# A change to a kernel

A Trainium2 kernel in raw Bass. Each change is traced through the code before it is run; then its result is given, and at the end why.

## The inputs

From the reference program:

~~~python
D_MODEL = 1024
BATCH = 1
SEQ = 512
DEPTH = 1
HEAD_DIM = 64
ATTN_SCALE = HEAD_DIM ** -0.5
SWA_Q_HEADS = 8
SWA_KV_HEADS = 2
SWA_GROUP = SWA_Q_HEADS // SWA_KV_HEADS
SWA_WINDOW = 128
SWA_BLOCK = 128
MOBA_HEADS = 8
MOBA_BLOCK = 256
MOBA_TOPK = 3
MOBA_Q_CHUNK = 32
NUM_BUCKETS = 32
MAX_EXACT = NUM_BUCKETS // 2
MAX_DISTANCE = 2048
N_ATTN_HEADS = SWA_Q_HEADS + MOBA_HEADS
SWA_Q_W = SWA_Q_HEADS * HEAD_DIM
SWA_KV_W = SWA_KV_HEADS * HEAD_DIM
MOBA_W = MOBA_HEADS * HEAD_DIM
N_BRANCHES = 2
IN_WIDTHS = (SWA_Q_W, SWA_KV_W, SWA_KV_W, MOBA_W, MOBA_W, MOBA_W, D_MODEL, D_MODEL)
IN_TOTAL = SWA_Q_W + 2 * SWA_KV_W + 3 * MOBA_W + N_BRANCHES * D_MODEL
D_FF = 4 * D_MODEL
N_MOD = 6
RMS_EPS = 1e-6
DEPTH_2 = 2
CHUNK = 64
N_A = DEPTH_2 // 2
N_B = DEPTH_2 - N_A
CONV_WIDTH = 3
N_HEADS = 16
HEAD_DIM_2 = D_MODEL // N_HEADS
D_FF_2 = -(-8 * D_MODEL // (3 * 256)) * 256
Q_BLOCK = 128
LN_EPS = 1e-5
DEEPNORM_ALPHA = (2.0 * DEPTH_2) ** 0.25
def setup_inputs(seed=0):
    out = dict(first_inputs(seed))
    for name, value in second_inputs(seed + 1).items():
        if name != "x":
            out[name + "_2"] = value
    return out
def setup_inputs(seed=0):
    import zlib
    import numpy as np
    out = dict(_drawn_inputs(seed))
    spreads = {}
    factors = {'norm1_g': 8.0,
     'norm2_g': 3.367,
     'attn_sinks': 64.0,
     'final_g': 2.922,
     'b_ada_2': 4.093,
     'w_ada_kv_2': 2.913,
     'b_ada_kv_2': 8.0,
     'w_k_2': 5.517,
     'w_f_2': 8.0,
     'b_f_2': 8.0,
     'attn_w_q_2': 5.52}
    for name, (base, spread) in spreads.items():
        noise = np.random.default_rng([zlib.crc32(name.encode()), seed]).standard_normal(out[name].shape)
        drawn = base * np.exp(spread * noise) if base else spread * noise
        out[name] = __import__('jax').numpy.asarray(drawn.astype(out[name].dtype))
    for name, factor in factors.items():
        out[name] = (out[name] * factor).astype(out[name].dtype)
    return out
~~~

## The kernel

This version passes the check below. Parts that the changes do not touch are left out, as marked.

~~~python
import math
from contextlib import ExitStack
import numpy as np
import concourse.bass as bass
from concourse import mybir
F = mybir.dt.float32
R = mybir.dt.float32r
ALU = mybir.AluOpType
ACT = mybir.ActivationFunctionType
P = 128
T = 512
D = 1024
KT = D // P
# ... lines 14 to 19 left out
NW = 2
# ... lines 21 to 40 left out
def constants():
# ... lines 42 to 44 left out
    c[:, C_ONE:C_ONE + P] = 1.0 / D
    j = np.arange(T)
    c[:, C_MASK:C_MASK + T] = np.where(384 + i[:, None] - j[None, :] >= 0, 0.0, NEG)
    c[:, C_HEAD:C_HEAD + 16] = (i[:, None] % 32 == np.arange(16)[None, :])
    hot = np.zeros((33, 1024), np.float32)
    for col, dist, ok in [(m, 511 - m, 511 - m >= 0) for m in range(640)] + \
# ... lines 51 to 56 stand in the diff
    def up(self, *event, by=1):
        self.n += by
        return self.also(*event, by=by)
    def also(self, *event, by=1):
        assert self.at.setdefault(event, self.n) == self.n, event
# ... lines 62 to 65 left out
    def wait_ge(self, signal, *event):
        if self.counting:
            return
        value = signal.at[event]
        if value > self.met.get(signal.sem.name, 0):
            self.met[signal.sem.name] = value
            self.eng.wait_ge(signal.sem, value)
# ... lines 73 to 79 left out
SLOTS = []
# ... lines 81 to 121 left out
AT_FOX = len(SLOTS)
# ... lines 123 to 125 left out
AT_O = len(SLOTS)
for _g in range(4):
# ... lines 128 to 134 stand in the diff
LEAD = {"causal": [8, 8, 8, 9, 10, 11, 12, 12], "swa": [10, 11, 12, 12, 12, 13]}
NORM = {"causal": 1, "swa": 0}
# ... lines 137 to 142 left out
    kind, slot = job
# ... lines 144 to 155 left out
def attention_steps(kinds, jobs, quota, first):
    steps, pieces = [], []
    n_heads = len(kinds)
# ... lines 159 to 192 left out
    steps.append(("norm", 0))
    fill(1)
    for g in (0, 1):
        steps.append(("t", 0, g))
        fill(1)
    for n, kind in enumerate(kinds):
        nxt = n + 1 < n_heads
        seq = SEQ[kind]
        extra = max(0, quota[n] - len(seq))
# ... lines 202 to 207 stand in the diff
                steps.append((step[1], n + 1, int(step[2])))
# ... lines 209 to 214 stand in the diff
    return steps
JOBS1 = [("qb0", 3), ("qb1", 4), ("k1", 5), ("v1", 6), ("k0", 7), ("v0", 8), ("g0", 9), ("g1", 10)]
STEPS1 = attention_steps(["swa"] * 8 + ["causal"] * 8, JOBS1, [8] * 16, 4)
JOBS2 = [(f"f{w}{g}", AT_FOX + 2 * g + (w == "v")) for g in (1, 2, 3) for w in "kv"] + [("o", AT_O)]
STEPS2 = attention_steps(["causal"] * 16, JOBS2, [8] * 12 + [3] * 4, AT_FOX + 3)
ADA = []
def plan_ada(name, row0, nrows, col0, which):
    ADA.extend((name, row0 + r, col0 + r // P, which) for r in range(0, nrows, 256))
plan_ada("ada_t", 0, 2048, 0, 0)
ADA_STREAM = len(ADA)
# ... lines 225 to 252 left out
FIRST_ADA = [_j + 4 * _w for _j in range(4) for _w in range(2)]
for _j in FIRST_ADA:
    ADA_BUF[_j] = ("start", _j)
def build(nc, a, out_t, scratch):
    with ExitStack() as ctx:
        names = [0]
# ... lines 259 to 265 stand in the diff
        WL = sb(ctx, [NW, 2048], R)
        H_t = sb(ctx, [2, KT, T], R)
        csb = [sb(ctx, [D], F) for _ in range(2)]
        vec = sb(ctx, [NV], F)
        mods = sb(ctx, [160], F)
        cst = sb(ctx, [2 * P + 16], F)
        cols = sb(ctx, [64], F)
        stat = sb(ctx, [2, 5, 4], F)
        small = sb(ctx, [32], F)
        wfr = sb(ctx, [P], F)
        ada_mem, norm_mem = {}, {}
# ... lines 277 to 279 left out
        with ExitStack() as ph:
            ada_mem["start"] = [sb(ph, [2048], F)[:, :] for _ in range(8)]
            norm_mem["n1"] = norm_memory(ph)
            tb33 = sb(ph, [16], F)
            hot = sb(ph, [1024], F)
            rrow = sb(ph, [1024], F)
# ... lines 286 to 344 left out
        col4 = cols[:, 56:64]
        X = [x_t[:, k, :] for k in range(KT)]
# ... lines 347 to 352 stand in the diff
        sp_b = [xf[:, 0:1280], xf[:, 1280:2560]]
        bias_b = [xf[:, 2560:3072], xf[:, 3072:3584]]
        vt_b = X[7]
# ... lines 356 to 418 left out
        def signals(text):
            return [Signal(ctx.enter_context(nc.semaphore(n))) for n in text.split()]
        mm, = signals("matmul_group_done")
# ... lines 422 to 424 left out
        c_in = signals("c_landed c2_landed")
        x_in = signals("x0_landed x1_landed xr0_landed xr1_landed")
        cst_in, vec_in, sink_in, bf_in, tab_in, hot_in, wf_in = signals(
            "consts_landed vecs_landed sinks_landed bf_landed table_landed hot_landed wf_landed")
        rows_out, skew_a, skew_b, keep_out, keep_in, out_done = signals(
            "bias_rows_stored skew0_stored skew1_stored x_kept x_back out_stored")
        mask_in, = signals("mask_landed")
        bias_in = signals("bias0_landed bias1_landed")
        w_hi, w_lo_d, w_lo_p = signals("weight_hi weight_lo_by_dve weight_lo_by_pool")
# ... lines 434 to 447 stand in the diff
            for e in () if on.counting else engines:
                on.wait_ge(ends[e, s], "end", s)
        ends = {}
        def at_end(e, s, signal):
            ends[e, s] = signal
            signal.also("end", s)
        def program_pe(pe, on):
            slot, freed = [0], {}
            def take(kind, w, r0, c0):
                n = slot[0]
                assert SLOTS[n] == (kind, w, r0, c0), (n, SLOTS[n], kind, w, r0, c0)
                slot[0] += 1
                return n
            def claim(b):
                for signal, event in freed.pop(b, ()):
                    on.wait_ge(signal, *event)
            def mm3(o, wh, wl, xh, xl, first, last):
                pe.matmul(o, wh, xh, start=first, stop=False)
# ... lines 466 to 472 stand in the diff
                for s in range(nslots):
                    n = take("A", w, r0 + 512 * s, c0)
# ... lines 475 to 485 left out
                    ks = range(4 * s, 4 * s + 4)
# ... lines 487 to 506 left out
                            ins.then_inc(mm.sem, mm.up("slot", n))
# ... lines 508 to 514 left out
            def norm_finish(site, layer, acc, rs_last):
# ... lines 516 to 519 left out
                if layer:
                    on.wait_ge(p_sum, "dsum", site, 7)
# ... lines 522 to 533 left out
                for i, c in enumerate(blocks):
                    on.wait_ge(d_norm, site, "diag", i)
                    ins = pe.matmul(r[:, c], ones, m["rs"][:, c], start=True, stop=True)
                ins.then_inc(mm.sem, mm.up(site, "rs"))
                freed[5] = [(d_norm, (site, rs_last, 7))]
            def score(st, h, i, bank):
                hd = heads[st][h]
                k0, _, N = score_span(hd, i)
                tok, kr = blocks[i], slice(k0, k0 + N)
# ... lines 543 to 548 stand in the diff
                    on.wait_ge(p_zero, "zero", st, hd["zero"])
                o = psum[bank][:, 0:N]
                pe.matmul(o, hd["q"][0][:, tok], hd["k"][0][:, kr], start=True, stop=False)
                pe.matmul(o, hd["q"][1][:, tok], hd["k"][0][:, kr], start=False, stop=False)
                ins = pe.matmul(o, hd["q"][0][:, tok], hd["k"][1][:, kr], start=False, stop=st == 1)
                if st == 2:
                    on.wait_ge(p_fox, "af", h)
                    on.wait_ge(a_gate, "bf")
# ... lines 557 to 559 left out
            def transposes(st, h, g, bank):
                hd = heads[st][h]
                claim(bank)
                for n, (i, col) in enumerate(group_blocks(hd["kind"], g)):
                    if i == 3:
                        on.wait_ge(a_exp, "scaled", st, h, 3)
                    else:
                        on.wait_ge(d_soft, "scaled", st, h, i)
# ... lines 568 to 570 left out
            def weighted(st, h, j):
# ... lines 572 to 584 left out
                pe.matmul(o, vl, ph, start=False, stop=j == 3, skip_group_check=True).then_inc(mm.sem, mm.up("sum", st, h, j))
# ... lines 586 to 597 left out
            def job_unit(name, n, i, u, bank, site):
                hi, lo = slot_view(WH, n), slot_view(WL, n)
                if u == 0:
                    slot_lo(on, n)
                    claim(bank)
                if name[-2:-1] == "v" and name != "kva":
# ... lines 604 to 613 stand in the diff
                    ins.then_inc(mm.sem, mm.up("job", n, i))
                    freed[bank] = job_frees(name, i)
                    if i == 1:
                        mm.also("slot", n)
# ... lines 618 to 634 left out
            def attention(st, site, tiles_done, turns_done):
                tile, turn, scored = [tiles_done], [turns_done], [0]
                for step in stage_steps[st]:
                    what = step[0]
# ... lines 639 to 649 left out
                    elif what == "score":
                        score(st, step[1], step[2], scored[0] % 2)
                        scored[0] += 1
                    elif what == "t":
                        transposes(st, step[1], step[2], 2 + turn[0] % 2)
                        turn[0] += 1
                    elif what == "v":
                        weighted(st, step[1], step[2])
# ... lines 658 to 667 stand in the diff
            for c in range(3):
                take("B", "w_in", 0, 256 * c)
# ... lines 670 to 676 stand in the diff
            claim(2)
            on.wait_ge(a_evac, "vt")
# ... lines 679 to 681 left out
            freed[2] = [(d_lo, ("va", 0))]
            attention(1, "h1", 6, 1)
            at_end("pe", 1, mm)
# ... lines 685 to 723 left out
            def ffn2(l, site, AC, h, spare):
                def act_of(n):
                    return lambda k: (AC[n % 2][:, 0, k % 4, :], AC[n % 2][:, 1, k % 4, :], [(d_lo, ("act2", l, n, k % 4))])
                for f in range(5):
                    if f == 4:
# ... lines 729 to 743 left out
                        order = [4, 5, 6, 7, 0, 1, 2, 3]
# ... lines 745 to 835 left out
        def turned_free(on, st, h, g):
            if h:
                last = {"causal": g, "swa": 2 * g + 1}[heads[st][h - 1]["kind"]]
                if last < 4:
                    on.wait_ge(mm, "sum", st, h - 1, last)
# ... lines 841 to 848 left out
        HALVES = {s: [(f"h{s[1]}", k) for k in range(KT)] for s in ("n1", "n2", "n3", "n4", "n6")}
# ... lines 850 to 852 left out
        def norm_buffers(site):
            m = norm_mem[site]
            return list(m["sq"]) + ([] if site in ("n1", "n2") else [m["acc"]])
        def chunks():
            return [(n, i) for n in range(6) for i in range(2 if n == 4 else 4)]
        HIDDEN = {c: at for at, c in enumerate(chunks())}
        def program_act(act, on):
            slot = [0]
            def convert(n):
                on.wait_ge(raw_in[n % NRAW], "landed", n)
                if n >= NW:
                    on.wait_ge(mm, "slot", n - NW)
                act.activation(WH[:, n % NW, :], raw[:, n % NRAW, :], ACT.Copy).then_inc(w_hi.sem, w_hi.up("slot", n))
# ... lines 866 to 872 stand in the diff
                    slot[0] += 1
                    if slot[0] < len(SLOTS) and slot[0] not in PIECED:
                        convert(slot[0])
            def square(site, k, signal, *event):
# ... lines 877 to 883 left out
                act.activation(dst, X[k], ACT.Square).then_inc(a_norm.sem, a_norm.up(site, "sq", k))
            def root(site, layer, eps):
                v, q = col4[:, 0:4], psum[3]
                on.wait_ge(mm, site, "sums")
                if layer:
                    act.activation(col4[:, 4:8], q[:, 4:8], ACT.Square).then_inc(a_norm.sem, a_norm.up(site, "squared"))
                    on.wait_ge(d_norm, site, "var")
                    act.activation(v, v, ACT.Sqrt, bias=eps).then_inc(a_norm.sem, a_norm.up(site, "root"))
                else:
                    act.activation(v, q[:, 0:4], ACT.Sqrt, bias=eps).then_inc(a_norm.sem, a_norm.up(site, "root"))
            def shift(site, spare):
                on.wait_ge(mm, site, "shift")
                act.activation(norm_mem[site]["s"], psum[spare][:, :], ACT.Copy, scale=8.0).then_inc(
                    a_norm.sem, a_norm.up(site, "shift"))
            def modulate(site, name, k, src, A, B, fold, dst):
                bufs, order = norm_buffers(site), HALVES[site]
                at = order.index((name, k))
                b = bufs[at % len(bufs)]
# ... lines 902 to 908 stand in the diff
                if name in H_FREE:
                    on.wait_ge(mm, H_FREE[name])
                act.activation(dst[0][:, k, :], b, ACT.Copy).then_inc(a_hi.sem, a_hi.up(name, k))
            def next_piece(k):
                if slot[0] + 1 in PIECED and 1 <= k <= 4:
                    piece(slot[0] + 1, k - 1)
            def normed(site, name, A, B, fold, src=None):
                for k in range(KT):
                    modulate(site, name, k, src[k % 2] if src else X[k], A, B, fold, HALVES_OF.get(name, HH))
                    if name != "h5":
                        next_piece(k)
            def queries(name, t, bank, *event):
                on.wait_ge(mm, *event)
                act.activation(of_queries(name)[:, 0, t, :], psum[bank][:, :], ACT.Copy, scale=QSCALE).then_inc(
                    a_hi.sem, a_hi.up(name, t))
            def keys(name, bank, n, i):
                on.wait_ge(mm, "job", n, i)
                for k, src, hi, lo in halves_of_keys(name, bank, i):
                    act.activation(hi, src, ACT.Copy).then_inc(a_hi.sem, a_hi.up(name, k))
            def evacuate(name, n, i, bank):
                if name[0] == "q":
                    queries(name[:2], 2 * int(name[2]) + i, bank, "job", n, i)
                elif name[0] == "g":
                    k = 2 * int(name[1]) + i
                    on.wait_ge(mm, "job", n, i)
                    act.activation(sg_b[k], psum[bank][:, :], ACT.Copy).then_inc(a_evac.sem, a_evac.up("gate", k))
                elif name[-2] == "k":
                    kv_free(on, name)
                    keys(name, bank, n, i)
                else:
                    kv_free(on, name)
                    on.wait_ge(mm, "job", n, i)
                    src, hi, lo = places_of_values(name, bank, i)
                    act.activation(hi, src, ACT.Copy).then_inc(a_hi.sem, a_hi.up(name, i))
            def exponentials(st, h, i):
                mx, neg, sm, es, rs = stats(h)
# ... lines 945 to 947 left out
                if i == 3 and heads[st][h]["sink"] is not None:
                    on.wait_ge(sink_in, "landed")
                    act.activation(es, neg, ACT.Exp, bias=heads[st][h]["sink"]).then_inc(a_exp.sem, a_exp.up("sink", st, h))
            def attention(st, tiles_done, turns_done):
                tile, turn = tiles_done, turns_done
                for step in stage_steps[st]:
                    what = step[0]
# ... lines 955 to 964 left out
                    elif what == "norm":
                        h = step[1]
                        on.wait_ge(a_exp, "exp", st, h, 3)
                        on.wait_ge(d_soft, "recip", st, h)
                        act.activation(prob(st, h, 3), prob(st, h, 3), ACT.Copy, scale=stats(h)[4][:, 3:4]).then_inc(
                            a_exp.sem, a_exp.up("scaled", st, h, 3))
                    elif what == "t":
                        h, g = step[1:]
                        src, hi, lo = weights_turned(st, h, g, 2 + turn % 2)
                        turn += 1
# ... lines 975 to 981 stand in the diff
                        on.wait_ge(mm, "sum", st, h, 3)
# ... lines 983 to 1007 stand in the diff
            on.wait_ge(d_norm, "n1", "times", 7)
            act.activation(vt_b, psum[7][:, :], ACT.Copy).then_inc(a_evac.sem, a_evac.up("vt"))
            on.wait_ge(mm, "vt")
            act.activation(v_view(KV1[0])[:, 0, :, 0:P], psum[2][:, :].rearrange("p (t n) -> p t n", t=4), ACT.Copy).then_inc(
                a_hi.sem, a_hi.up("va", 0))
            attention(1, 6, 1)
            at_end("act", 1, a_hi)
            def merged(k):
                on.wait_ge(p_ew, "merged", k)
                act.activation(MG[:, 0, k, :], m_b[k % 4], ACT.Copy).then_inc(a_hi.sem, a_hi.up("mg", k))
            for hf in range(2):
                if hf:
                    take(2)
                    for i in range(4):
                        on.wait_ge(mm, "ga", 1, i)
                        on.wait_ge(d_evac, "yb", 0, i)
                        act.activation(sg_b[i], psum[i][:, :], ACT.Sigmoid).then_inc(a_evac.sem, a_evac.up("ga", 1, i))
                else:
                    for i in range(4):
                        on.wait_ge(a_evac, "gate", i)
                        act.activation(sg_b[i], sg_b[i], ACT.Sigmoid).then_inc(a_evac.sem, a_evac.up("ga", 0, i))
                take(1)
                take(2)
                for i in range(4):
                    on.wait_ge(mm, "gb", hf, i)
                    on.wait_ge(d_evac, "ya", hf, i)
                    act.activation(sg_b[i], psum[i][:, :], ACT.Sigmoid).then_inc(a_evac.sem, a_evac.up("gb", hf, i))
# ... lines 1035 to 1061 left out
                        a_norm.sem, a_norm.up("silu", 1))
# ... lines 1063 to 1095 left out
            def ffn2(l, site, AC, spare, g_b, f_b):
                def gates(n, width, bank0):
                    for i in range(width):
                        at = HIDDEN[n, i]
# ... lines 1100 to 1195 left out
            for k in range(KT):
                on.wait_ge(d_norm, "n7", "times", k)
                act.activation(X[k], X[k], ACT.Identity, bias=b[:, k:k + 1], scale=g[:, k:k + 1]).then_inc(
                    a_norm.sem, a_norm.up("n7", "scaled", k))
        def program_dve(dve, on):
            slot = [0]
            def convert(n):
                on.wait_ge(w_hi, "slot", n)
                dve.tensor_tensor(WL[:, n % NW, :], raw[:, n % NRAW, :], WH[:, n % NW, :].bitcast(F), ALU.subtract).then_inc(
                    w_lo_d.sem, w_lo_d.up("slot", n))
            def ada_sum(j):
# ... lines 1207 to 1215 stand in the diff
                for _ in range(count):
                    n = slot[0]
                    slot[0] += 1
                    if n + 1 < len(SLOTS) and n + 1 not in PIECED:
                        convert(n + 1)
                    for j in ADA_SUMS.get(n, ()):
                        ada_sum(j)
            def silu(which, *parts):
                on.wait_ge(a_norm, "silu", which)
                w = D // len(parts)
                for i, b in enumerate(parts):
                    c = csb[which][:, w * i:w * (i + 1)]
                    ins = dve.tensor_tensor(c, c, b[:, 0:w], ALU.mult)
                ins.then_inc(d_ada.sem, d_ada.up("silu", which))
            def mod_bias(col0, n, vcol):
                on.wait_ge(d_ada, "sum", ada_columns(col0, n)[-1])
                on.wait_ge(vec_in, "landed")
                dve.tensor_tensor(mods[:, col0:col0 + n], mods[:, col0:col0 + n], vec[:, vcol:vcol + n], ALU.add).then_inc(
                    d_cols.sem, d_cols.up("mod", col0))
            def fold(name, A, B, v_shift, v_scale, g, b, *mod):
                on.wait_ge(d_cols, "mod", *mod)
                dve.scalar_tensor_tensor(out=A, in0=mod8(v_scale), scalar=1.0, in1=g, op0=ALU.add, op1=ALU.mult)
                if b is None:
                    dve.tensor_copy(B, mod8(v_shift)).then_inc(d_cols.sem, d_cols.up("fold", name))
                    return
                dve.scalar_tensor_tensor(out=B, in0=mod8(v_scale), scalar=1.0, in1=b, op0=ALU.add, op1=ALU.mult).then_inc(
                    d_cols.sem, d_cols.up("scale", name))
# ... lines 1243 to 1254 left out
            def add(site, k):
                m = norm_mem[site]
                on.wait_ge(a_norm, site, "sq", k)
                if k > 1:
                    on.wait_ge(d_norm, "acc", site, k - 1)
                dve.tensor_tensor(m["acc"], m["acc"], m["sq"][(k - 1) % 2], ALU.add).then_inc(
                    d_norm.sem, d_norm.up("acc", site, k))
# ... lines 1262 to 1267 left out
            def diagonal(site, layer):
                v, dg = col4[:, 0:4], norm_mem[site]["rs"]
                if layer:
                    on.wait_ge(a_norm, site, "squared")
                    dve.tensor_tensor(v, psum[3][:, 0:4], col4[:, 4:8], ALU.subtract).then_inc(
                        d_norm.sem, d_norm.up(site, "var"))
                on.wait_ge(a_norm, site, "root")
                dve.reciprocal(v, v).then_inc(d_norm.sem, d_norm.up(site, "recip"))
                on.wait_ge(d_norm, site, "recip")
                on.wait_ge(cst_in, "landed")
                for i, c in enumerate(blocks):
                    dve.tensor_scalar(dg[:, c], ident, v[:, i:i + 1], float(D), ALU.mult, ALU.mult).then_inc(
                        d_norm.sem, d_norm.up(site, "diag", i))
            def low(site, name, k):
                bufs, order = norm_buffers(site), HALVES[site]
                b, dst = bufs[order.index((name, k)) % len(bufs)], HALVES_OF.get(name, HH)
                on.wait_ge(a_hi, name, k)
                dve.tensor_tensor(dst[1][:, k, :], b, dst[0][:, k, :].bitcast(F), ALU.subtract).then_inc(
                    d_lo.sem, d_lo.up(name, k))
# ... lines 1287 to 1301 left out
                        d_norm.sem, d_norm.up(site, "times", k))
# ... lines 1303 to 1317 left out
            def evacuate(name, i, bank):
                if name[0] == "q":
                    queries(name[:2], 2 * int(name[2]) + i, bank)
                elif name[0] == "g":
                    pass
                elif name[-2] == "k":
                    keys(name, bank, i)
                else:
                    src, hi, lo = places_of_values(name, bank, i)
                    low_half(lo, src, hi, name, i)
            def score(st, h, i, bank):
                hd = heads[st][h]
                mx, neg, sm, es, rs = stats(h)
# ... lines 1331 to 1345 left out
            def normalise(st, h):
                mx, neg, sm, es, rs = stats(h)
                if heads[st][h]["sink"] is not None:
                    on.wait_ge(a_exp, "sink", st, h)
                    dve.tensor_tensor(sm, sm, es, ALU.add).then_inc(d_soft.sem, d_soft.up("total", st, h))
                    on.wait_ge(d_soft, "total", st, h)
                on.wait_ge(a_exp, "exp", st, h, 3)
                dve.reciprocal(rs, sm).then_inc(d_soft.sem, d_soft.up("recip", st, h))
                on.wait_ge(d_soft, "recip", st, h)
                for i in range(3):
                    dve.tensor_scalar(prob(st, h, i), prob(st, h, i), rs[:, i:i + 1], 1.0, ALU.mult, ALU.mult).then_inc(
                        d_soft.sem, d_soft.up("scaled", st, h, i))
            def attention(st, tiles_done, turns_done):
                tile, turn, scored = tiles_done, turns_done, 0
                for step in stage_steps[st]:
                    what = step[0]
# ... lines 1362 to 1367 left out
                    elif what == "score":
                        score(st, step[1], step[2], scored % 2)
                        scored += 1
                    elif what == "norm":
                        normalise(st, step[1])
                    elif what == "t":
                        h, g = step[1:]
# ... lines 1375 to 1381 stand in the diff
                        low_half(hd["q"][1][r, :], psum[4 + h % 2][r, :], hd["q"][0][r, :], "out", st, h)
            for i, v in enumerate((0.0, RMS_EPS, LN_EPS)):
# ... lines 1384 to 1397 stand in the diff
                on.wait_ge(d_ada, "sum", 4 + j)
                dve.tensor_tensor(cB[:, s], mods[:, s], vec[:, s], ALU.add)
                dve.tensor_tensor(mods[:, r], mods[:, r], vec[:, r], ALU.add).then_inc(d_cols.sem, d_cols.up("mod", "scale", j))
# ... lines 1401 to 1420 stand in the diff
            low_half(vv[:, 1, :, 0:P], psum[2][:, :].rearrange("p (t n) -> p t n", t=4), vv[:, 0, :, 0:P], "va", 0)
            attention(1, 6, 1)
            at_end("dve", 1, d_lo)
            def merged(k):
                low_half(MG[:, 1, k, :], m_b[k % 4], MG[:, 0, k, :], "mg", k)
            for hf in range(2):
# ... lines 1427 to 1429 left out
                for i in range(4):
                    on.wait_ge(a_evac, "ga", hf, i)
# ... lines 1432 to 1434 left out
                    dve.tensor_tensor(m_b[i], psum[4 + i][:, :], sg_b[i], ALU.mult).then_inc(
                        d_evac.sem, d_evac.up("ya", hf, i))
                take(2)
                take(1)
                for i in range(4):
                    on.wait_ge(a_evac, "gb", hf, i)
                    on.wait_ge(mm, "yb", hf, i)
                    if hf or i >= 2:
                        on.wait_ge(p_ew, "merged", 4 * hf + i - 2)
                    dve.tensor_tensor(y_b[i % 2], psum[4 + i][:, :], sg_b[i], ALU.mult).then_inc(
                        d_evac.sem, d_evac.up("yb", hf, i))
# ... lines 1446 to 1538 left out
            def ffn2(l, site, AC, f_b, mod, x_before, before):
                V = 6 + 6 * l
                def ups(n, width, bank0):
                    for i in range(width):
                        at = HIDDEN[n, i]
# ... lines 1544 to 1549 left out
                            d_evac.sem, d_evac.up("up", l, n, i))
# ... lines 1551 to 1560 left out
                for f in range(5):
                    if f == 4:
# ... lines 1563 to 1565 left out
                        order = [4, 5, 6, 7, 0, 1, 2, 3]
# ... lines 1567 to 1658 left out
        def program_pool(pool, on):
            slot = [0]
            def piece(n, c):
                s = slice(512 * c, 512 * c + 512)
                on.wait_ge(w_hi, "slot", n, c)
                pool.tensor_tensor(WL[:, n % NW, s], raw[:, n % NRAW, s], WH[:, n % NW, s].bitcast(F), ALU.subtract).then_inc(
                    w_lo_p.sem, w_lo_p.up("slot", n, c))
                if c == 3:
                    w_lo_p.also("slot", n)
            def take(count):
                for _ in range(count):
                    n = slot[0]
                    slot[0] += 1
                    if AT_BRANCH <= n < AT_MLP:
                        for j in ADA_LOADS.get(n, ()):
                            ada_load(j)
            def ada_load(j):
                name, row = ADA[j][0], ADA[j][1]
                if j >= ADA_STREAM + 2:
                    on.wait_ge(d_ada, "sum", j - 2)
                signal = ada_landed(j)
                pool.dma_start(ada_buffer(j).rearrange("p (a k) -> p a k", a=2),
                               a[name][row:row + 256, :].rearrange("(a p) k -> p a k", p=P)).then_inc(
                    signal.sem, signal.up("landed", j, by=16))
# ... lines 1683 to 1699 left out
            def start(st, h):
# ... lines 1701 to 1713 left out
                on.wait_ge(a_gate, "bf")
                on.wait_ge(p_fox, "ones of BF")
                pool.tensor_scalar(AFr[h % 2][:, :], AF, hmask[:, h:h + 1], 1.0, ALU.mult, ALU.mult).then_inc(
                    p_fox.sem, p_fox.up("af", h))
                if h == 1:
                    kv_free(on, "fk1")
                    on.wait_ge(p_fox, "af", 1)
                    for v in zero_places(KV2[1]):
                        ins = pool.memset(v, 0.0)
                    ins.then_inc(p_zero.sem, p_zero.up("zero", 2, 1))
                    on.wait_ge(p_zero, "zero", 2, 1)
            def attention(st):
                for step in stage_steps[st]:
                    what = step[0]
                    if what == "take":
                        slot[0] += 1
                    elif what == "piece":
                        piece(step[1], step[2])
                    elif what == "start":
# ... lines 1733 to 1735 left out
            pool.dma_start(vec[:, :], a["vecs"]).then_inc(vec_in.sem, vec_in.up("landed", by=16))
            pool.dma_start(small[:, 0:8], a["sinks"]).then_inc(sink_in.sem, sink_in.up("landed", by=16))
# ... lines 1738 to 1745 stand in the diff
                ins.then_inc(p_zero.sem, p_zero.up("zero", 1, i))
            on.wait_ge(p_zero, "zero", 1, 1)
            take(3)
            attention(1)
            at_end("pool", 1, w_lo_p)
            stage_end(on, 1, "pe", "act", "dve")
            pool.dma_start(wfr[:, :].rearrange("p (k n) -> p k n", k=8), a["w_f_2"].rearrange("(k p) n -> p k n", p=P)).then_inc(
                wf_in.sem, wf_in.up("landed", by=16))
            for hf in range(2):
# ... lines 1755 to 1757 left out
                for i in range(4):
                    on.wait_ge(d_evac, "yb", hf, i)
                    pool.tensor_tensor(m_b[i], m_b[i], y_b[i % 2], ALU.add).then_inc(
                        p_ew.sem, p_ew.up("merged", 4 * hf + i))
# ... lines 1762 to 1765 left out
            for f in range(8):
                take(2)
                for i in range(4):
                    on.wait_ge(a_evac, "mi", f, i)
                    pool.tensor_tensor(f3_b[i], f3_b[i], f3_b[i], ALU.mult).then_inc(p_ew.sem, p_ew.up("squared", f, i))
# ... lines 1771 to 1813 left out
                pool.tensor_tensor(z3, z3, z2, ALU.mult).then_inc(p_fox.sem, p_fox.up("times", n))
# ... lines 1815 to 1840 left out
        def program_sp(sp, on):
            slot = [0]
            def load(n):
                kind, w, r0, c0 = SLOTS[n]
                kt, nn = SHAPE[kind]
                signal = raw_in[n % NRAW]
                if n >= NRAW:
                    on.wait_ge(w_lo_p if n - NRAW in PIECED else w_lo_d, "slot", n - NRAW)
                sp.dma_start(raw[:, n % NRAW, :].rearrange("p (kt n) -> p kt n", kt=kt),
                             a[w][r0:r0 + kt * P, c0:c0 + nn].rearrange("(kt p) n -> p kt n", p=P)).then_inc(
                    signal.sem, signal.up("landed", n, by=16))
            def ada_load(j):
                name, row = ADA[j][0], ADA[j][1]
                signal = ada_landed(j)
                part, i = ADA_BUF[j]
# ... lines 1856 to 1862 stand in the diff
                    signal.sem, signal.up("landed", j, by=16))
            def take(count):
                for _ in range(count):
                    n = slot[0]
                    slot[0] += 1
                    if n + 3 < len(SLOTS):
                        load(n + 3)
                    if not AT_BRANCH <= n < AT_MLP:
# ... lines 1871 to 1885 stand in the diff
                ada_load(j)
            load(2)
            def spread(signal, h0, c0, n):
                on.wait_ge(rows_out, "stored")
                sp.dma_start(bass.AP(tensor=skew.tensor, offset=h0 * SKEW, ap=[[n + 1, P], [SKEW, 8], [1, n]]),
                             bass.AP(tensor=table.tensor, offset=h0 * ROW + c0, ap=[[0, P], [ROW, 8], [1, n]])).then_inc(
# ... lines 1892 to 1901 left out
            sp.dma_start(csb[1][:, :], a["c_b2"]).then_inc(c_in[1].sem, c_in[1].up("landed", by=16))
# ... lines 1903 to 1910 left out
            on.wait_ge(p_x, "n5", 7)
# ... lines 1912 to 1945 left out
def kernel(**inputs):
# ... lines 1947 to 1964 left out
    order = np.concatenate([np.arange(64) + 64 * (t + 4 * two) for t in range(4) for two in range(2)])
# ... lines 1966 to 1988 left out
~~~

## The check

Each version is built for the chip and then run in the instruction-level simulator with its race detector on. The run must end, and the outputs must be finite and agree with the reference within bounds. A version can fail by a data race, a semaphore race, a deadlock, NaN or inf, wrong values, a read of memory that it has not written, or a refusal by the build. The simulator fills memory that was never written with NaN and refuses most reads of bytes that still belong to an earlier tile. The race detector takes semaphore waits and drains, with what follows from them, as order. Queue order serves between TensorE's matmuls and transposes, except in the row-tile case below; on another engine it does not order a compute instruction's write after an earlier compute instruction's read, whatever the distance. It also counts as data races, when nothing orders them, two engines on one PSUM bank and 32-partition quadrant, reads included; two matmuls from different row tiles of one tiling mode into one bank and quadrant; and two Pool instructions in which different Q7 cores both read or both write the same 16 partitions, the cores being counted from each operand's start partition. A wait on an engine's compute instruction covers its earlier compute instructions. Most reads of SBUF or PSUM bytes last written under another tensor's name are refused, padding included.

## Change 1, to the kernel above

~~~diff
--- before.py
+++ after.py
@@ -51,6 +51,7 @@
                          [(640 + m, 255 - m, 0 <= 255 - m < 128) for m in range(384)]:
         hot[int(buckets(np.array(dist))) if ok else 32, col] = 1.0
     return c, hot
+QA_BANKS = [(6, 7), (0, 4)]
 class Signal:
     def __init__(self, sem):
         self.sem, self.n, self.at = sem, 0, {}
@@ -128,7 +129,7 @@
     plan_b("attn_w_o_2", 256 * _g)
 AT_LAST = len(SLOTS)
 plan_ffn2(1)
-PIECED = set(range(4, 12)) | set(range(AT_FOX + 3, AT_O + 2)) | {
+PIECED = {0, 1} | set(range(4, 12)) | set(range(AT_FOX + 3, AT_O + 2)) | {
     s + 1 for s in (AT_MLP, AT_CONV, AT_FFN, AT_Q, AT_LAST)}
 SEQ = {"causal": ["v0", "t2", "v1", "t3", "+t0", "v2", "+t1", "v3"],
        "swa": ["v0", "v1", "+t0", "v2", "v3", "+t1"]}
@@ -202,6 +203,8 @@
         for at, step in enumerate(seq):
             if at == NORM[kind] and nxt:
                 steps.append(("norm", n + 1))
+            if at == 2 and n:
+                steps.append(("out", n - 1))
             if step[0] != "+":
                 steps.append((step[0], n, int(step[1])))
             elif nxt:
@@ -209,6 +212,7 @@
             lead = LEAD[kind][at]
             tiles(4 * n + (lead if nxt and kinds[n + 1] == kind else min(lead, 12)))
             fill(2 if at < extra else (1 if at < quota[n] else 0))
+    steps.append(("out", n_heads - 1))
     for _ in units:
         pass
     steps.extend(pieces)
@@ -259,7 +263,8 @@
         def sb(stack, shape, dt):
             names[0] += 1
             return stack.enter_context(nc.sbuf_tensor(f"t{names[0]}", [P] + shape, dt))
-        psum = [ctx.enter_context(nc.psum_tensor(f"ps{i}", [P, T], F)) for i in range(8)]
+        banks = ctx.enter_context(nc.psum_tensor("ps", [P, 8 * T], F))
+        psum = [banks[:, T * i:T * (i + 1)] for i in range(8)]
         x_t = sb(ctx, [KT, T], F)
         raw = sb(ctx, [NRAW, 2048], F)
         WH = sb(ctx, [NW, 2048], R)
@@ -347,6 +352,7 @@
         HH = halves(H_t)
         hq = halves(KVt[:, 0:8192].rearrange("p (s k n) -> p s k n", s=2, k=KT))
         xf = x_t[:, :, :].rearrange("p k n -> p (k n)")
+        cs_first = banks[:, T:3 * T]
         blocks = [slice(i * P, (i + 1) * P) for i in range(4)]
         skew, table = scratch["skew"], scratch["table"]
         x_keep = scratch["x"][:, :].rearrange("(kt p) n -> p kt n", p=P)
@@ -434,14 +440,16 @@
         a_evac, a_hi, a_norm, a_exp, a_gate = signals("act_evacuated act_hi_half act_norm_step act_probabilities act_forget")
         d_cols, d_ada, d_lo, d_evac, x_res, d_norm, d_soft, d_fox = signals(
             "dve_columns dve_ada_sum dve_lo_half dve_evacuated residual_added dve_norm_step dve_softmax_step dve_forget")
-        p_sum, p_ew, p_x, p_zero, p_fox = signals(
-            "pool_norm_sum pool_elementwise pool_x_scaled pool_zeroed pool_forget")
+        p_lo, p_sum, p_ew, p_x, p_zero, p_fox = signals(
+            "pool_lo_half pool_norm_sum pool_elementwise pool_x_scaled pool_zeroed pool_forget")
         every = [mm, *raw_in, *ada_in["sp"], *ada_in["pool"], *ada_first, *c_in, *x_in, cst_in, vec_in, sink_in, bf_in, tab_in, hot_in,
                  wf_in, rows_out, skew_a, skew_b, keep_out, keep_in, out_done, mask_in, *bias_in, w_hi, w_lo_d, w_lo_p, a_evac, a_hi, a_norm,
-                 a_exp, a_gate, d_cols, d_ada, d_lo, d_evac, x_res, d_norm, d_soft, d_fox, p_sum, p_ew, p_x, p_zero, p_fox]
+                 a_exp, a_gate, d_cols, d_ada, d_lo, d_evac, x_res, d_norm, d_soft, d_fox, p_lo, p_sum, p_ew, p_x, p_zero, p_fox]
         def ada_landed(j):
             part, i = ADA_BUF[j]
             return ada_first[i] if part == "start" else ada_in["pool" if part == "branch" else "sp"][i]
+        def lows_of(name):
+            return p_lo if name == "h1" else d_lo
         def slot_lo(on, n):
             on.wait_ge(w_lo_p if n in PIECED else w_lo_d, "slot", n)
         def stage_end(on, s, *engines):
@@ -466,7 +474,7 @@
                 pe.matmul(o, wh, xl, start=False, stop=False)
                 return pe.matmul(o, wl, xh, start=False, stop=last)
             def of_h(site):
-                return lambda k: (HH[0][:, k, :], HH[1][:, k, :], [(d_lo, (site, k))])
+                return lambda k: (HH[0][:, k, :], HH[1][:, k, :], [(lows_of(site), (site, k))])
             def of_tile(t, name, *more):
                 return lambda k: (t[:, 0, k, :], t[:, 1, k, :], [(d_lo, (name, *more, k))])
             def gemm_a(w, r0, c0, nslots, src, bset, key, frees, last="i", mid=None, first=None):
@@ -543,6 +551,8 @@
                 claim(bank)
                 on.wait_ge(d_lo, *hd["qt"])
                 on.wait_ge(d_lo, *hd["kt"])
+                if st == 1 and 4 <= h < 8:
+                    on.wait_ge(d_lo, "out", 1, h - 4)
                 if (st, hd["zero"]) == (2, 0):
                     on.wait_ge(d_evac, "zero", 2, 0)
                 else:
@@ -604,10 +614,10 @@
                     half, tok = u // 4, blocks[2 * i + u // 4]
                     o = psum[bank][:, 256 * half:256 * half + 256]
                     for kt in (2 * (u % 4), 2 * (u % 4) + 1):
-                        on.wait_ge(d_lo, site, kt)
+                        on.wait_ge(lows_of(site), site, kt)
                         ins = mm3(o, HH[0][:, kt, tok], HH[1][:, kt, tok], hi[:, kt, :], lo[:, kt, :], kt == 0, kt == 7)
                 else:
-                    on.wait_ge(d_lo, site, u)
+                    on.wait_ge(lows_of(site), site, u)
                     ins = mm3(psum[bank][:, :], hi[:, u, blocks[i]], lo[:, u, blocks[i]], HH[0][:, u, :], HH[1][:, u, :],
                               u == 0, u == 7)
                 if u == 7:
@@ -658,10 +668,11 @@
             on.wait_ge(tab_in, "landed")
             on.wait_ge(hot_in, "landed")
             on.wait_ge(d_cols, "neg")
-            for i, (c0, n) in enumerate(((0, 512), (512, 128), (640, 384))):
-                pe.matmul(psum[i][0:16, 0:n], tb33[0:33, :], hot[0:33, c0:c0 + n], start=True, stop=True).then_inc(
+            for i, bank in enumerate((0, 4)):
+                pe.matmul(psum[bank][0:16, :], tb33[0:33, :], hot[0:33, T * i:T * (i + 1)], start=True, stop=True).then_inc(
                     mm.sem, mm.up("row", i))
-                freed[i] = [(a_evac, ("row", i))]
+                freed[bank] = [(a_evac, ("row", i))]
+            freed[1] = freed[2] = [(a_evac, ("cs", 1)), (d_ada, ("sum", 7))]
             on.wait_ge(cst_in, "landed")
             norm_finish("n1", False, d_norm, "times")
             at_end("pe", 0, mm)
@@ -670,7 +681,7 @@
             for n, us in ((0, (0, 1)), (0, (2, 3)), (1, (0, 1, 2, 3)), (0, (4, 5)), (1, (4,)), (0, (6, 7)), (1, (5, 6, 7))):
                 for u in us:
                     for i in range(2):
-                        job_unit(f"qa{n}", n, i, u, 6 - 2 * n + i, "h1")
+                        job_unit(f"qa{n}", n, i, u, QA_BANKS[n][i], "h1")
             for i in range(2):
                 for u in range(8):
                     job_unit("kva", 2, i, u, 6 + i, "h1")
@@ -866,7 +877,8 @@
             def piece(n, c):
                 s = slice(512 * c, 512 * c + 512)
                 on.wait_ge(raw_in[n % NRAW], "landed", n)
-                on.wait_ge(mm, "slot", n - NW)
+                if n >= NW:
+                    on.wait_ge(mm, "slot", n - NW)
                 act.activation(WH[:, n % NW, s], raw[:, n % NRAW, s], ACT.Copy).then_inc(w_hi.sem, w_hi.up("slot", n, c))
             def take(count):
                 for _ in range(count):
@@ -902,7 +914,7 @@
                 on.wait_ge(d_cols, *fold)
                 on.wait_ge(d_norm, site, "times", k)
                 if at >= len(bufs):
-                    on.wait_ge(d_lo, *order[at - len(bufs)])
+                    on.wait_ge(lows_of(name), *order[at - len(bufs)])
                 act.activation(b, src, ACT.Identity, bias=B[:, k:k + 1], scale=A[:, k:k + 1]).then_inc(
                     a_norm.sem, a_norm.up(site, "mod", name, k))
                 on.wait_ge(a_norm, site, "mod", name, k)
@@ -975,7 +987,7 @@
                         on.wait_ge(mm, "turned", st, h, g)
                         turned_free(on, st, h, g)
                         act.activation(hi, src, ACT.Copy).then_inc(a_hi.sem, a_hi.up("pt", st, h, g))
-                    elif what == "v" and step[2] == 3:
+                    elif what == "out":
                         h = step[1]
                         hd = heads[st][h]
                         r = slice(hd["r0"], hd["r0"] + 64)
@@ -983,25 +995,33 @@
                         act.activation(hd["q"][0][r, :], psum[4 + h % 2][r, :], ACT.Copy).then_inc(
                             a_hi.sem, a_hi.up("out", st, h))
             on.wait_ge(c_in[0], "landed")
-            act.activation(ada_mem["start"][0][:, 0:D], csb[0][:, :], ACT.Sigmoid).then_inc(a_norm.sem, a_norm.up("silu", 0))
-            for i, (c0, n) in enumerate(((0, 512), (512, 128), (640, 384))):
+            act.activation(ada_mem["start"][7][:, 0:D], csb[0][:, :], ACT.Sigmoid).then_inc(a_norm.sem, a_norm.up("silu", 0))
+            for i, bank in enumerate((0, 4)):
                 on.wait_ge(mm, "row", i)
-                act.activation(rrow[0:16, c0:c0 + n], psum[i][0:16, 0:n], ACT.Copy).then_inc(a_evac.sem, a_evac.up("row", i))
+                act.activation(rrow[0:16, T * i:T * (i + 1)], psum[bank][0:16, :], ACT.Copy).then_inc(
+                    a_evac.sem, a_evac.up("row", i))
             on.wait_ge(d_cols, "eps")
             for k in range(KT):
                 square("n1", k, x_in[k // 4], "landed")
+            for c in range(4):
+                piece(0, c)
             root("n1", False, rmse)
-            convert(0)
             for k in range(KT):
                 modulate("n1", "h1", k, X[k], cA, cB, ("fold", "h1", k // 2), HH)
                 if k == 3:
-                    take(1)
-            at_end("act", 0, a_hi)
-            stage_end(on, 0, "pe", "dve")
+                    for c in range(4):
+                        piece(1, c)
+            on.wait_ge(d_ada, "sum", 7)
+            for i in range(2):
+                act.activation(csb[0][:, T * i:T * (i + 1)], cs_first[:, T * i:T * (i + 1)], ACT.Copy).then_inc(
+                    a_evac.sem, a_evac.up("cs", i))
+            at_end("act", 0, a_evac)
+            slot[0] = 1
+            stage_end(on, 0, "pe", "dve", "pool")
             on.wait_ge(rows_out, "stored")
             for n in range(2):
                 for i in range(2):
-                    evacuate(f"qa{n}", n, i, 6 - 2 * n + i)
+                    evacuate(f"qa{n}", n, i, QA_BANKS[n][i])
                 take(1)
             keys("ka", 6, 2, 0)
             on.wait_ge(mm, "job", 2, 1)
@@ -1207,9 +1227,12 @@
                 on.wait_ge(ada_landed(j), "landed", j)
                 which, col = ADA[j][3], ADA[j][2]
                 on.wait_ge(d_ada, "silu", which)
+                if j >= ADA_STREAM and not which:
+                    on.wait_ge(a_evac, "cs", 1)
+                cs = cs_first if j < ADA_STREAM else csb[which][:, :]
                 for i in range(2):
                     v = ada_buffer(j)[:, i * D:(i + 1) * D]
-                    ins = dve.tensor_tensor_reduce(out=v, in0=v, in1=csb[which][:, :], scale=1.0, scalar=0.0, op0=ALU.mult,
+                    ins = dve.tensor_tensor_reduce(out=v, in0=v, in1=cs, scale=1.0, scalar=0.0, op0=ALU.mult,
                                                    op1=ALU.add, accum_out=mods[:, col + i:col + i + 1])
                 ins.then_inc(d_ada.sem, d_ada.up("sum", j))
             def take(count, sums=True):
@@ -1375,7 +1398,7 @@
                         src, hi, lo = weights_turned(st, h, g, 2 + turn % 2)
                         turn += 1
                         low_half(lo, src, hi, "pt", st, h, g)
-                    elif what == "v" and step[2] == 3:
+                    elif what == "out":
                         h = step[1]
                         hd = heads[st][h]
                         r = slice(hd["r0"], hd["r0"] + 64)
@@ -1384,14 +1407,11 @@
                 ins = dve.memset(cols[:, i:i + 1], v)
             ins.then_inc(d_cols.sem, d_cols.up("eps"))
             dve.memset(tb33[32:33, :], NEG).then_inc(d_cols.sem, d_cols.up("neg"))
-            silu(0, ada_mem["start"][0])
-            for k in range(1, KT):
-                add("n1", k)
-            diagonal("n1", False)
-            on.wait_ge(mm, "n1", "rs")
-            for k in range(KT):
-                dve.tensor_tensor(X[k], X[k], psum[5][:, :], ALU.mult).then_inc(d_norm.sem, d_norm.up("n1", "times", k))
-            convert(0)
+            on.wait_ge(a_norm, "silu", 0)
+            for i in range(2):
+                s = slice(T * i, T * (i + 1))
+                ins = dve.tensor_tensor(cs_first[:, s], csb[0][:, s], ada_mem["start"][7][:, s], ALU.mult)
+            ins.then_inc(d_ada.sem, d_ada.up("silu", 0))
             def two_columns(j):
                 s, r = slice(2 * j, 2 * j + 2), slice(8 + 2 * j, 10 + 2 * j)
                 on.wait_ge(vec_in, "landed")
@@ -1401,20 +1421,31 @@
                 on.wait_ge(d_cols, "mod", "scale", j)
                 dve.scalar_tensor_tensor(out=cA[:, s], in0=mods[:, r], scalar=1.0, in1=vec8("norm1_g")[:, s], op0=ALU.add,
                                          op1=ALU.mult).then_inc(d_cols.sem, d_cols.up("fold", "h1", j))
+            def times(*ks):
+                for k in ks:
+                    dve.tensor_tensor(X[k], X[k], psum[5][:, :], ALU.mult).then_inc(d_norm.sem, d_norm.up("n1", "times", k))
             ada_sum(0)
-            for j in range(4):
+            ada_sum(4)
+            two_columns(0)
+            for k in range(1, KT):
+                add("n1", k)
+            diagonal("n1", False)
+            on.wait_ge(mm, "n1", "rs")
+            times(0, 1)
+            ada_sum(1)
+            times(2, 3)
+            ada_sum(5)
+            two_columns(1)
+            times(4, 5, 6, 7)
+            for j in (2, 3):
+                ada_sum(j)
                 ada_sum(4 + j)
                 two_columns(j)
-                if j < 3:
-                    ada_sum(j + 1)
-                if j == 2:
-                    take(1)
-                low("n1", "h1", 2 * j)
-                low("n1", "h1", 2 * j + 1)
-            at_end("dve", 0, d_lo)
+            at_end("dve", 0, d_cols)
+            slot[0] = 1
             for n in range(2):
                 for i in range(2):
-                    evacuate(f"qa{n}", i, 6 - 2 * n + i)
+                    evacuate(f"qa{n}", i, QA_BANKS[n][i])
                 take(1)
             keys("ka", 6, 0)
             vv = v_view(KV1[0])
@@ -1738,8 +1769,22 @@
             pool.dma_start(small[0:16, 8:9], a["b_f"]).then_inc(bf_in.sem, bf_in.up("landed", by=16))
             pool.dma_start(tb33[0:32, :], a["rel_bias"]).then_inc(tab_in.sem, tab_in.up("landed", by=16))
             pool.dma_start(hot[0:33, :], a["hot"]).then_inc(hot_in.sem, hot_in.up("landed", by=16))
+            def low(k):
+                on.wait_ge(a_hi, "h1", k)
+                pool.tensor_tensor(HH[1][:, k, :], norm_buffers("n1")[k % 2], HH[0][:, k, :].bitcast(F), ALU.subtract).then_inc(
+                    p_lo.sem, p_lo.up("h1", k))
+            for c in range(4):
+                piece(0, c)
+            for k in range(4):
+                low(k)
+            for c in range(4):
+                piece(1, c)
+            for k in range(4, KT):
+                low(k)
+            at_end("pool", 0, p_lo)
             stage_end(on, 0, "pe", "act", "dve")
             on.wait_ge(rows_out, "stored")
+            on.wait_ge(p_lo, "h1", 7)
             for i in range(2):
                 for v in zero_places(KV1[i]):
                     ins = pool.memset(v, 0.0)
@@ -1856,7 +1901,7 @@
                 before = [b for b in range(j) if ADA_BUF[b] == (part, i)]
                 if before:
                     on.wait_ge(d_ada, "sum", before[-1])
-                elif j == 0:
+                elif j == 7:
                     on.wait_ge(d_ada, "silu", 0)
                 sp.dma_start(ada_buffer(j).rearrange("p (a k) -> p a k", a=2),
                              a[name][row:row + 256, :].rearrange("(a p) k -> p a k", p=P)).then_inc(
@@ -1871,15 +1916,17 @@
                         for j in ADA_LOADS.get(n, ()):
                             ada_load(j)
             sp.dma_start(csb[0][:, :], a["c_b"]).then_inc(c_in[0].sem, c_in[0].up("landed", by=16))
+            ada_load(0)
+            ada_load(4)
             for hf in range(2):
                 k0 = 4 * hf
                 sp.dma_start(x_t[:, k0:k0 + 4, :], a["x_t"][k0 * P:(k0 + 4) * P, :].rearrange("(kt p) n -> p kt n", p=P)).then_inc(
                     x_in[hf].sem, x_in[hf].up("landed", by=16))
             load(0)
-            for j in FIRST_ADA[0:4]:
-                ada_load(j)
+            ada_load(1)
+            ada_load(5)
             load(1)
-            for i in range(3):
+            for i in range(2):
                 on.wait_ge(a_evac, "row", i)
             sp.dma_start(table, rrow[0:16, :]).then_inc(rows_out.sem, rows_out.up("stored", by=16))
             for j in FIRST_ADA[4:8]:
~~~

### Trace

1. Hunks in order.
   - `QA_BANKS` gives the qa1 job banks 0 and 4.
   - `PIECED` gains slots 0 and 1.
   - The step list gains `("out", h)`, emitted at `at == 2` of the next head and once after the last.
   - PSUM becomes one tensor `banks`; `cs_first` is banks 1 and 2.
   - New semaphore `p_lo`, with `lows_of("h1")` pointing at it.
   - `score` gains a wait for heads 4 to 7.
   - The bias-row matmuls go from three to two, in banks 0 and 4.
   - ACT converts slots 0 and 1 by piece, uses `start[7]` for the sigmoid, copies `cs_first` to `csb[0]`, and ends stage 0 on `a_evac`.
   - DVE keeps silu in PSUM and interleaves the ada sums with the norm.
   - Pool makes the low halves of slots 0 and 1 and of h1.
   - SP reorders its early loads.

2. PSUM tensor. It is 8*512*4 = 16384 bytes per partition, exactly the PSUM size. `psum[i]` covers one 2 KiB bank, so matmul outputs stay inside one bank. The later `[:, :]`, row slices and `rearrange` calls act on a plain unit-step slice.

3. Bias rows. `psum[bank][0:16, :]` takes `hot` columns 0:512, then 512:1024. ACT copies each to the matching half of `rrow`, and SP waits for rows 0 and 1. All 1024 columns are covered. The `freed` entries of banks 0 and 4 name the copies, and the `claim` calls of qa1 wait on them.

4. Silu. ACT writes `start[7][:, 0:D]`. DVE waits `a_norm, "silu", 0`, multiplies into banks 1 and 2 as fp32, and raises `d_ada`. Is `start[7]` loaded too early? `elif j == 7` waits for that increment, which follows both reads. Buffers 0, 4, 1, 5, 2, 6, 3 are distinct and need no such wait.

5. Ada sums. `tensor_tensor_reduce` takes `in0` from SBUF and `in1` from PSUM, so it has one PSUM tensor input, which is legal. It spans two banks, and the Trainium skill's advanced details page allows several banks in one read. The order is 0, 4, 1, 5, 2, 6, 3, 7, so `sum 7` is the last. For two_columns(j), `sum 4+j` follows `sum j` each time.

6. Return to SBUF. ACT waits `sum 7`, then overwrites `csb[0]`; DVE's only earlier read of it is behind that count. Sums with j >= 8 wait `a_evac, "cs", 1`. PE's `freed[1]` and `freed[2]` hold both the copy and `sum 7`, so neither a score in bank 1 nor the vt work in bank 2 meets DVE or ACT.

7. Deadlock in stage 0?
   - SP issues c, ada 0 and 4, x, slot 0, ada 1 and 5, slot 1, and only then waits for the rows.
   - DVE's early sums 0 and 4 need only those DMAs and silu.
   - ACT runs squares, pieces of slot 0, root, modulates 0 to 3, pieces of slot 1, modulates 4 to 7.
   - Pool runs pieces 0, lows 0 to 3, pieces 1, lows 4 to 7.
   - Modulate 2 waits low 0, and modulate 4 waits low 2 and fold 2; DVE produces fold 2 with no dependence on modulates.
   - No cycle appears.

8. Slots. ACT's `piece` waits on `mm` only for n >= 2. Pool writes `WL` and at c == 3 records `"slot", n`. PE and SP choose `w_lo_p` through `PIECED`. Setting `slot[0] = 1` makes the next `take` convert slot 2, as earlier. DVE skips `ADA_SUMS.get(0)`; that table is left out.

9. h1 lows. Pool reads `norm_buffers("n1")[k % 2]` after `a_hi h1 k`. Reuse of a buffer by ACT waits `p_lo` of k-2. `add` uses `% 2`, which agrees with two buffers. PE waits `lows_of(site)` in both forms of `job_unit` and in `of_h`. All operands start at partition 0, so each Q7 core keeps its own partitions. The later memsets, which may start elsewhere, stand behind `on.wait_ge(p_lo, "h1", 7)`.

10. Stage 0 memory. Pool's last reads of the norm buffers, lows 6 and 7, are not covered by ACT's last modulate, which waited only for low 5. ACT's new `stage_end(on, 0, "pe", "dve", "pool")` covers them before its first stage-1 write. DVE's printed stage-1 writes follow ACT halves and inherit this order. SP's own stage 0 wait, if it has one, is in left-out lines. If it names only pe, act and dve while SP fills stage-1 memory lying over those buffers, a race would follow. That cannot be seen.

11. Delayed "out". For head h it comes at `at == 2` of h+1. PE reuses bank 4 + h%2 at head h+2, later in the list, and head h+1 uses the other bank. Could `score` of a partner head read q rows while they are rewritten? For swa, a lead of 13 at the end of head h+1 gives 4h+17 tiles, so score(h+4, 0) is issued there. The new wait `d_lo, "out", 1, h - 4` orders it, and "out" of h is already earlier in the list, so no cycle forms. For causal heads a lead of 12 gives 4h+16 tiles, which stops before head h+4. A partner at h+1 has all its scores by `tiles(4n+8)`, ahead of the sum ACT waits for.

12. The "o" job reads attention outputs. Units needing a late head before its "out" could block. The last four quotas are 3 each, and any units still left after the heads would follow the final "out". The exact unit order is left out, and no blocking unit is shown.

13. Weighing. The riskiest new access is Pool's read of the stage 0 norm buffers, closed for ACT by `stage_end(on, 0, "pe", "dve", "pool")` and left open only for unseen SP lines. Next is the late output write over q, closed by the wait in `score`. No printed line fails, so the forecast is a pass, with a data race as the main alternative.

Verdict before the run: it passes the check (chance of passing: 68 in 100).

### Result

The version passed the check. It also gave the right result on a Trainium2 chip.

## Why change 1 passed

A near version failed with a data race:

~~~text
PsumBankConflict: PSUM bank conflict (core 0): DVE READ(ps) and the earlier Activation READ(ps) both use PSUM bank 1, partitions 0-31, and nothing orders them: the earlier instruction is Activation instruction #2 and engine DVE is only synchronized with Activation instructions through #1.
Prior Instruction I-10521 : ACT Activation wait:S[dve_ada_sum]>=1 out=[dt.float32@t6_set:[[1024, 128], [1, 512]]] in=[dt.float32@ps_set+512:[[4096, 128], [1, 512]], 0, 1, 0] func=ActivationFunctionType.Copy  update:S[act_evacuated]++1
[cut]
~~~

From that version to this one:

~~~diff
--- before.py
+++ after.py
@@ -997,8 +997,4 @@
             on.wait_ge(c_in[0], "landed")
             act.activation(ada_mem["start"][7][:, 0:D], csb[0][:, :], ACT.Sigmoid).then_inc(a_norm.sem, a_norm.up("silu", 0))
-            on.wait_ge(d_ada, "silu", 0)
-            for i in range(2):
-                act.activation(csb[0][:, T * i:T * (i + 1)], cs_first[:, T * i:T * (i + 1)], ACT.Copy).then_inc(
-                    a_evac.sem, a_evac.up("cs", i))
             for i, bank in enumerate((0, 4)):
                 on.wait_ge(mm, "row", i)
@@ -1016,5 +1012,9 @@
                     for c in range(4):
                         piece(1, c)
-            at_end("act", 0, a_hi)
+            on.wait_ge(d_ada, "sum", 7)
+            for i in range(2):
+                act.activation(csb[0][:, T * i:T * (i + 1)], cs_first[:, T * i:T * (i + 1)], ACT.Copy).then_inc(
+                    a_evac.sem, a_evac.up("cs", i))
+            at_end("act", 0, a_evac)
             slot[0] = 1
             stage_end(on, 0, "pe", "dve", "pool")
~~~

The delicate place is `cs_first = banks[:, T:3 * T]`, PSUM banks 1 and 2. DVE writes it once. Each first-stage `ada_sum` then reads it as `in1=cs`, and ACT reads it to refill `csb[0]`. Two readers would harm no data in SBUF. In PSUM, two engines on one bank and quadrant must be ordered, reads included; the check states this, and the Trainium skill's PSUM page measured the ScalarE-read with VectorE-read collision on trn2.

The line that keeps it right is `on.wait_ge(d_ada, "sum", 7)` before the two copies. DVE's sums run 0, 4, 1, 5, 2, 6, 3, 7, so that count covers every read of `cs_first`. Sums from 8 on with `which` 0 read `csb[0]` behind `on.wait_ge(a_evac, "cs", 1)`. PE is held off by `freed[1] = freed[2]`, which names both the copy and sum 7.

The near version waited only for `on.wait_ge(d_ada, "silu", 0)`. Its message shows the ACT copy with `wait:S[dve_ada_sum]>=1` reading `ps_set+512`, which is bank 1. DVE was synchronized with ACT only through instruction #1, likely the sigmoid. The DVE read is likely the first `tensor_tensor_reduce` of `ada_sum(0)`, since the message prints no text for it.

The trace in hindsight. The forecast was right. Step 6 decided it, with the wait on `sum 7`. It used that wait to protect the overwrite of `csb[0]` and to keep PE out of the banks. It never named the ACT read of `cs_first` against the DVE reads, which is the conflict the near version met, and step 13 ranked a Pool read as riskiest instead.

Step 6 is false in "Sums with j >= 8 wait `a_evac, "cs", 1`": the code asks `if j >= ADA_STREAM and not which`, so sums with `which` 1 skip it.

Step 10 left SP's unseen lines open, and step 12 the unseen unit order; the pass shows no race or deadlock there. Step 8's `ADA_SUMS.get(0)` also rested on a left-out table.

To carry over. When an operand read by many instructions moves from SBUF to PSUM, check that every other engine's access to those banks, reads included, is ordered against all of those reads and not only against the write that filled them.
